# A change to a kernel

A Trainium2 kernel in Tile. Each change is traced through the code before it is run; then its result is given, and at the end why.

## The inputs

From the reference program:

~~~python
D_MODEL = 1024
BATCH = 1
SEQ = 1024
DEPTH = 1
DEC_BATCH = 8
DEC_SEQ = 1
PAST_LEN = 1024
PAGE_SIZE = 128
HEAD_DIM = 64
N_HEADS_A = D_MODEL // 128
N_KV_A = N_HEADS_A // 4
GROUP_A = N_HEADS_A // N_KV_A
CMP_BLK = 32
CMP_STRIDE = 16
SLC_BLK = 64
N_SEL = 16
WINDOW = 512
Q_BLOCK = 128
C_CONV = D_MODEL // 2
CONV_W = 31
N_MEM = 256
N_HEADS_M = 4
D_FF = ((8 * D_MODEL // 3 + 127) // 128) * 128
FFN_CONV_W = 3
ROPE_THETA = 500000.0
ROPE_DIM = HEAD_DIM // 4
EPS = 1e-6
BIG = 1e9
N_ROW_COMP = 4
Q_A_COLS = N_HEADS_A * HEAD_DIM
KV_A_COLS = 3 * 2 * N_KV_A * HEAD_DIM
GATE_A_COLS = 3 * N_HEADS_A
GLU_COLS = 2 * C_CONV
Q_M_COLS = N_HEADS_M * HEAD_DIM
MERGE_COLS = 3 * D_MODEL
IN_COLS = Q_A_COLS + KV_A_COLS + GATE_A_COLS + GLU_COLS + Q_M_COLS + MERGE_COLS
kernel_name = 'nsa_conformer_memory_hybrid_step'
~~~

The reference program's inputs, by name, type and shape:

~~~text
x_prompt: float32 [1, 1024, 1024]
x_sample: float32 [8, 1, 1024]
cache_nsa: float32 [1, 80, 128, 4, 2, 64]
cache_win: float32 [1, 8, 512, 2, 2, 64]
cache_conv: float32 [1, 8, 30, 512]
cache_ffn: float32 [1, 8, 2, 2816]
cache_mem: float32 [1, 8, 256, 2, 4, 64]
page_table: int32 [8, 8]
mem_prompt: float32 [1, 256, 1024]
norm_attn: float32 [1, 1024]
w_in: float32 [1, 1024, 5656]
q_norm: float32 [1, 64]
k_norm: float32 [1, 3, 64]
cmp_pe: float32 [1, 2, 32, 64]
w_cmp: float32 [1, 2, 32, 64, 64]
w_o_nsa: float32 [1, 512, 1024]
conv_w: float32 [1, 31, 512]
conv_b: float32 [1, 512]
conv_ln_g: float32 [1, 512]
conv_ln_b: float32 [1, 512]
w_o_conv: float32 [1, 512, 1024]
norm_mem: float32 [1, 1024]
w_mem_kv: float32 [1, 1024, 512]
mq_norm: float32 [1, 64]
mk_norm: float32 [1, 64]
w_o_mem: float32 [1, 256, 1024]
w_out: float32 [1, 1024, 1024]
norm_ffn: float32 [1, 1024]
w_ffn_up: float32 [1, 1024, 5632]
ffn_conv_w: float32 [1, 3, 2816]
ffn_conv_b: float32 [1, 2816]
w_ffn_down: float32 [1, 2816, 1024]
~~~

## The kernel

This version passes the check below. Parts that the changes do not touch are left out, as marked.

~~~python
# ... lines 1 to 3 stand in the diff
import concourse.tile as tile
from concourse import mybir
F = mybir.dt.float32
R = mybir.dt.float32r
I32 = mybir.dt.int32
AF = mybir.ActivationFunctionType
OP = mybir.AluOpType
AX = mybir.AxisListType
PSUM = bass.MemoryType.PSUM
DRAM = bass.MemoryType.DRAM
T = 1032
TS = 1024
NB = 8
TW = 344
TH = 516
TP_ = 258
# ... lines 20 to 25 left out
for _n, _w in (("na", 8), ("nf", 8), ("nm", 8), ("qg", 1), ("kc", 1), ("ks", 1), ("kw", 1), ("mq", 1), ("mk", 1),
# ... lines 27 to 33 left out
class Op:
    pass
class Plan:
    LAT = {("PE", "ACT"): 200, ("PE", "DVE"): 290, ("ACT", "DVE"): 150, ("ACT", "PE"): 280, ("DVE", "PE"): 260,
# ... lines 38 to 44 stand in the diff
        return hasattr(x, "tensor") and hasattr(x, "ap")
    def box(self, x):
        t, ap, off = x.tensor, x.ap, x.offset
# ... lines 48 to 54 stand in the diff
        return "sbuf", (p, p + ap[0][1], f, f + 1 + sum((n - 1) * abs(s) for s, n in ap[1:])), (start, end, t.name)
    def touch(self, o, name, box, tile, write):
        t = tile if tile else (box[2], box[3], name)
        for part in range(t[0] // 512, (t[1] - 1) // 512 + 1):
            l = self.acc.setdefault((name, part), [])
            for b, q, w, u in l:
                if (write or w) and q is not o:
                    if u[2] == t[2]:
                        hit = b[0] < box[1] and box[0] < b[1] and b[2] < box[3] and box[2] < b[3]
                    else:
                        hit = u[0] < t[1] and t[0] < u[1]
                    if hit:
                        o.deps[q] = o.deps.get(q, False) or (w and not write)
            if write:
                l[:] = [e for e in l if not (box[0] <= e[0][0] and e[0][1] <= box[1] and
                                             (box[2] <= e[3][0] and e[3][1] <= box[3] if e[3][2] != t[2] else
                                              box[2] <= e[0][2] and e[0][3] <= box[3]))]
            l.append((box, o, write, t))
    def record(self, eng, method, f, a, k):
# ... lines 74 to 79 stand in the diff
        if "accum_out" in k:
            outs.append(k["accum_out"])
        if method == "tensor_tensor_reduce":
            outs.append(a[7])
        ins = [x for x in list(a[1:7]) + [v for n, v in k.items() if n not in ("out", "accum_out")] if self.is_ap(x)]
        if "in_offset" in k:
            ins.append(k["in_offset"].ap)
        for x in ins:
            self.touch(o, *self.box(x), False)
# ... lines 89 to 95 stand in the diff
        o.port = self.shared(eng, method, outs, ins)
        o.alts = None
        self.new.append(o)
        return o, outs, ins
    def record_any(self, forms):
        o, outs, ins = self.record(*forms[0])
        o.alts = {}
        for eng, method, f, a, k in forms:
# ... lines 104 to 109 stand in the diff
        self.new.append(o)
    @staticmethod
    def cost(eng, method, a, k, outs, ins):
        def size(x):
# ... lines 114 to 116 left out
        aps = sum(1 for x in ins if size(x) == 1 and n > 1)
        if "dma" in method:
            x = outs[0]
            return (1040.0, 3000) if eng == "POOL" else (max(500.0, math.prod(x.shape) / 89.0), 2000)
        if eng == "PE":
# ... lines 122 to 126 left out
        if eng == "ACT":
            return 0.8333 * n + (50.0 if psum else 92.0) + 95.0 * aps + (93.0 if "accum_out" in k else 0.0), 0
        if eng == "POOL":
# ... lines 130 to 133 left out
    def shared(eng, method, outs, ins):
        if eng == "POOL":
            return "dma" not in method
        if eng != "DVE":
            return False
        big = [x for x in ins if math.prod(x.shape[1:]) > 1 or math.prod(outs[0].shape[1:]) == 1]
        n = sum(1 for x in big if bass.MemoryType.PSUM not in str(x.space))
        return n > 1 or (n == 1 and len(big) == 1 and method in ("tensor_copy", "tensor_scalar") and bass.MemoryType.PSUM not in str(outs[0].space))
    def flush(self):
        users, heaps, n = {}, {}, 0
        self.held = {"DVE": 0.0, "POOL": 0.0}
        for o in self.new:
            o.left = len(o.deps)
            for q in o.deps:
# ... lines 148 to 153 stand in the diff
            for e, l in self.wait.items():
                f = self.free.get(e, 0.0)
                l = [o for o in l if o.alts is None or self.first(e, o)]
                if not l:
                    continue
                t = max(f, min(o.ready[e] for o in l))
                l = [o for o in l if o.ready[e] <= t + SLK[e]]
                o = min(l, key=lambda o: (o.prio, o.n))
                if e in OTHER and self.port(e, o) and self.held[OTHER[e]] > t + 100.0:
                    l = [x for x in l if not self.port(e, x) and max(t, x.ready[e]) + self.ns(e, x) <= self.held[OTHER[e]] + 100.0]
                    if l:
                        o = min(l, key=lambda o: (o.prio, o.n))
# ... lines 166 to 169 left out
            for x in (o.alts or (e,)):
                self.wait[x].remove(o)
            port = self.port(e, o)
            if o.alts:
                o.eng, (o.fn, o.ns, o.lat, o.port) = e, o.alts[e]
            if port and e in OTHER:
                t = max(t, self.held[OTHER[e]])
                self.held[e] = t + o.ns
            self.done.append(o)
            o.end = self.free[e] = t + o.ns
            o.fn()
            n -= 1
            for u in users.pop(o, ()):
# ... lines 183 to 188 stand in the diff
    @staticmethod
    def ns(e, o):
        return o.alts[e][1] if o.alts else o.ns
    def enter(self, o):
        o.ready = {e: max([self.after(q, e, raw) for q, raw in o.deps.items()] or [0.0]) for e in (o.alts or (o.eng,))}
        for e in o.ready:
            self.wait.setdefault(e, []).append(o)
    def finish(self, x, o):
        t = max(self.free.get(x, 0.0), o.ready[x])
        for q in self.wait[x]:
            if q is not o and (q.prio, q.n) < (o.prio, o.n) and q.ready[x] <= t:
                t += self.ns(x, q)
        if x in OTHER and o.alts[x][3]:
            t = max(t, self.held[OTHER[x]])
        t += o.alts[x][1]
        if x == "POOL" and o.alts[x][3]:
            u = max(self.free.get("POOL", 0.0), o.ready[x], self.held["DVE"])
            apart = max(0.0, self.free.get("DVE", 0.0) - u) if self.held["DVE"] < self.free.get("DVE", 0.0) else 0.0
            mine = 0.0
            for q in self.wait.get("DVE", ()):
                if q is not o and q.ready["DVE"] <= u + o.alts[x][1]:
                    if self.port("DVE", q):
                        mine += self.ns("DVE", q)
                    elif not q.alts:
                        apart += self.ns("DVE", q)
            t += PEN * min(mine, max(0.0, o.alts[x][1] - apart))
        return t
    def first(self, e, o):
        end = self.finish(e, o)
        for x in o.alts:
            if x != e and self.finish(x, o) < end:
                return False
        return True
    def after(self, q, e, raw):
        if q.eng == e and not raw:
            return q.end
        return q.end + q.lat + self.LAT.get((q.eng, e), 200)
OTHER = {"DVE": "POOL", "POOL": "DVE"}
PEN = 1.0
class Engine:
    def __init__(self, plan, name, eng):
        self._p, self._n, self._e = plan, name, eng
    def __getattr__(self, method):
        f = getattr(self._e, method)
        if not self._p.on:
            return f
        return lambda *a, **k: self._p.record(self._n, method, f, a, k)
class Arena:
    def __init__(self, nc, words, table):
        self.nc, self.table, self.live, self.count, self.at, self.twin = nc, table, {}, 0, {}, {}
        self.base = -(-nc.sbuf_base // 32) * 32
        nc.alloc_sbuf_tensor("slab", [128, words], F)
    def tensor(self, name, shape, dtype, word):
        self.count += 1
        x = self.nc.alloc_sbuf_tensor_at(f"{name}_{self.count}", list(shape), dtype, offset=self.base + 4 * word).ap()
# ... lines 244 to 249 left out
class Scope:
    def __init__(self, arena, name):
        self.arena, self.name, self.tiles, self.turn = arena, name, {}, {}
        self.at, self.end = arena.table[name]
        self.start = self.at
        for n, x in arena.live.items():
            assert self.end <= x.start or x.end <= self.start, (name, n)
        arena.live[name] = self
    def tile(self, shape, dtype, name, bufs=1):
        l = self.tiles.setdefault(name, [])
        i = self.turn.get(name, -1) + 1
        self.turn[name] = i
        if i < bufs:
            n = math.prod(shape[1:])
            s = self.at
            self.at += -(-n // 8) * 8
            assert self.at <= self.end, (self.name, self.at - self.start)
            x = self.arena.tensor(name, shape, dtype, s)
            l.append(x)
        return l[i % min(bufs, len(l))]
    def close(self):
# ... lines 271 to 280 stand in the diff
        return self.names[name][i % len(self.names[name])]
def drain(g):
    for _ in g:
# ... lines 284 to 306 left out
LAY = {"cp": (0, 1496), "rp": (1496, 6616), "rw": (6616, 8152), "fs": (6616, 8152), "xb": (28792, 37048), "xt": (8152, 24664),
       "x4": (24664, 28792), "wp": (24664, 28792), "x2": (37048, 45304), "us": (45304, 47904), "wx": (47904, 52512),
       "v1": (52512, 53200), "fa": (37048, 42216), "g0a": (8152, 16408), "g0b": (28792, 37048), "g1a": (16408, 28792),
       "g1b": (50464, 52528), "ga": (43240, 45304), "acc": (37048, 43240), "acc0": (45824, 47904), "ra": (45304, 45824),
       "rb": (52528, 53200), "hpool": (8152, 25784), "yp": (8152, 24664),
       **{n: (25784 + a, 25784 + a + b) for n, (a, b) in _REL.items()}}
B4 = {'S': (4, 5, 6), 'PT': (2, 3, 1), 'PV': (7,), 'pj': (0,)}
# ... lines 314 to 320 stand in the diff
def _body(tc, nc, d, top):
    dp = top.enter_context(tc.tile_pool(name="dp", bufs=1, space=DRAM))
    plan = Plan()
    arena = Arena(nc, WORDS, LAY)
    plan.at = arena.at
    bank = Banks(top.enter_context(tc.tile_pool(name="psum", bufs=1, space=PSUM)))
    bank.use(pj=(0, 1), tr=(2, 3), S=(4, 5), nn=(6,), sm=(7,))
    cp, rp, rw = [Scope(arena, n) for n in ("cp", "rp", "rw")]
    act, vec, pool, pe, sp = [Engine(plan, n, e) for n, e in (("ACT", nc.scalar), ("DVE", nc.vector), ("POOL", nc.gpsimd),
                                                              ("PE", nc.tensor), ("SP", nc.sync))]
    ET = mybir.EngineType
    MANUAL = {ET.PE, ET.Activation, ET.DVE, ET.Pool}
    plan.on = True
    def table(name):
        plan.table("ACT", lambda: tc.keep_in_program_order(nc.scalar.preload_act_table_set(name)))
    def hi(e, out, in_, scale=None):
        if e == "a":
            act.activation(out, in_, AF.Copy, scale=1.0 if scale is None else scale)
        elif e == "p":
            pool.tensor_scalar(out, in_, 1.0 if scale is None else scale, 0.0, op0=OP.mult, op1=OP.add)
        elif scale is None:
# ... lines 342 to 346 left out
    def either(*forms):
        plan.record_any([(e._n, m, getattr(e._e, m), a, k) for e, m, a, k in forms])
    def hi_(out, in_, engines="ap"):
        f = {"a": (act, "activation", (out, in_, AF.Copy), dict(scale=1.0)),
# ... lines 351 to 360 left out
    def halves2(z, x, f):
        act.activation(z, f, AF.Copy, scale=V("hs"))
# ... lines 363 to 378 left out
    def add_chunk(ap, n):
        ids = []
        for k0 in range(0, n, 4):
            m = min(4, n - k0)
            ids.append((len(specs), k0, m))
            specs.append((ap[:, k0:k0 + m], m))
        return ids
    LEAD = 3
    ws = {"dma": 0, "split": 0, "engines": E0, "lead": LEAD}
# ... lines 388 to 395 left out
        plan.prio = keep
        wt_tiles[i] = t
    def w_split(i):
# ... lines 399 to 409 left out
        plan.prio = keep
    def w_get(i):
        while ws["split"] < min(i + ws["lead"], len(specs)):
            while ws["dma"] < min(ws["split"] + 3, len(specs)):
                w_dma(ws["dma"])
                ws["dma"] += 1
            w_split(ws["split"])
            ws["split"] += 1
        while ws["dma"] < min(ws["split"] + 3, len(specs)):
            w_dma(ws["dma"])
            ws["dma"] += 1
        assert ws["split"] - i <= 5
        return w_tiles[i]
    def mm3(ps, wh, wl, xh, xl, start, stop, **k):
        pe.matmul(ps, wh, xh, start=start, stop=False, **k)
        pe.matmul(ps, wh, xl, start=False, stop=False, **k)
        pe.matmul(ps, wl, xh, start=False, stop=stop, **k)
    def unit(ids, ps, X, ks):
        c, nth = 0.0, 0
        for (i, k0, n) in ids:
            mine = [k for k in range(k0, k0 + n) if k in ks]
            if not mine:
                continue
            wh, wl = w_get(i)
            for k in mine:
                xh, xl = X(k)
                mm3(ps, wh[:, k - k0], wl[:, k - k0], xh, xl, k == ks[0], k == ks[-1])
# ... lines 437 to 461 left out
    xD = dp.tile([2, 8, 128, TH], F, name="xD")
# ... lines 463 to 471 left out
            return d.wmem[m]
        return d.w_in[{"a": W_A, "b": W_B, "qm": W_QM, "q": W_Q, "kv": W_KV, "gm": W_GM}[s] + m]
    for n in order:
# ... lines 475 to 480 stand in the diff
    vec.memset(nrm, 1.0)
    tiles = [(0, 128), (128, 128), (256, 88)]
    xns = {}
# ... lines 484 to 492 left out
    for _ in range(2):
# ... lines 494 to 512 left out
    def norm_in(t, gain, hh, hl):
        x = xns.pop(t)
        ts = tiles[:3 if t < 3 else 2]
        w = sum(n for _, n in ts)
        for i, (o, n) in enumerate(ts):
            junk = xp_.tile([128, 1024], F, name="junk")
            act.activation(junk[:n], x[:n, i], AF.Square, accum_out=nrm[:n, 3 * t + i, 0:1])
        c = slice(3 * t, 3 * t + len(ts))
        rstd(nrm[:, c, 0], 1.0 / 1024, nrm[:, c, 1], nrm[:, c, 2], len(ts))
        for i, (o, n) in enumerate(ts):
            a = (x[:n, i], x[:n, i], nrm[:n, 3 * t + i, 2:3], 1.0)
            either(*[(e, "tensor_scalar", a, dict(op0=OP.mult, op1=OP.mult)) for e in (pool, vec)])
        for k in range(8):
            tr = bank(("tr", "S")[k % 2])
            for i, (o, n) in enumerate(ts):
                pe.transpose(tr[:, o:o + n], x[:n, i, k * 128:(k + 1) * 128], ident[:n, :n])
            act.activation(hh[:, k], tr[:, :w], AF.Copy, scale=V(gain, k))
# ... lines 530 to 541 left out
    def memory():
        for m in range(4):
# ... lines 544 to 546 left out
            act.activation(z[:, :256], ps[:, :256], AF.Copy)
# ... lines 548 to 562 left out
    G = gp.tile([128, 4, 30 + T], F, name="G")
    CV = [gp.tile([128, T], F, name="CV")] + [G[:, c, 30:30 + T] for c in range(3)]
# ... lines 565 to 568 left out
    def conv(c):
        plan.opt, plan.prio = True, 8e5 + c
        acc = CV[c][:, 0:TS]
# ... lines 572 to 580 left out
        plan.opt, plan.prio = False, None
# ... lines 582 to 592 left out
    def post(n, t, ps):
# ... lines 594 to 633 left out
        if s == "kv":
            o = cf(n)
            act.activation(o[:, tok(t)], ps, AF.Copy)
# ... lines 637 to 647 left out
        if s == "gm":
            o = hpool.tile([128, TW], F, name="gst", bufs=GSB)
            keep, plan.prio = plan.prio, ws.get("prio", 5e5)
            act.activation(o, ps, AF.Copy)
            sp.dma_start(gmD[m, :, tok(t)], o)
            plan.prio = keep
# ... lines 654 to 659 left out
    def project(names, touter=False):
        seq = [(n, t) for t in range(3) for n in names] if touter else [(n, t) for n in names for t in range(3)]
        for n, t in seq:
# ... lines 663 to 668 left out
            if f:
                later.append(f)
# ... lines 671 to 688 left out
    act.activation(gah[:, :, 0:24], gaw, AF.Copy)
    vec.tensor_tensor(gah[:, :, 32:56], gaw, gah[:, :, 0:24].bitcast(F), op=OP.subtract)
    gat = gp2.tile([32, T], F, name="gat")
    for t in range(3):
        ps = bank("pj")
# ... lines 694 to 697 left out
        act.activation(z[0:32], ps[32:64, :TW], AF.Copy)
        vec.tensor_tensor(gat[0:24, tok(t)], ps[0:24, :TW], z[0:24], op=OP.add)
    act.activation(gat[0:24], gat[0:24], AF.Sigmoid)
    sp.dma_start(gaD, gat[0:24])
    table("natural_log_exp_and_others")
    drain(project(["qm0", "qm1"]))
# ... lines 704 to 709 stand in the diff
        K1 = mp.tile([128, 4, 256], R, name="k1m")
        K2 = mp.tile([128, 4, 256], R, name="k2m")
        KD = arena.plain(K2)
# ... lines 713 to 732 left out
        def scores(h, ip):
            S = bank("S")
# ... lines 735 to 748 left out
        def values(h, ip):
            Pm = st.pop((h, ip))
            tr = bank("tr")
            for kt in range(2):
                for a in range(2):
                    pe.transpose(tr[:, (2 * kt + a) * 128:(2 * kt + a + 1) * 128], Pm[:, a, kt * 128:(kt + 1) * 128], ident)
            ph = mp.tile([128, 512], R, name="mph", bufs=2)
            pl = mp.tile([128, 512], R, name="mpl", bufs=2)
            hi("a", ph, tr)
            lo("v", pl, tr, ph)
            yield 450.0
            pv = bank("sm")
            for kt in range(2):
                pe.matmul(pv[:, :256], VM[:, kt, h], ph[:, kt * 256:(kt + 1) * 256], start=(kt == 0), stop=False)
                pe.matmul(pv[:, :256], VM[:, kt, h], pl[:, kt * 256:(kt + 1) * 256], start=False, stop=(kt == 1))
            z = mp.tile([64, 256], F, name="mz", bufs=1)
            act.activation(z, pv[64:128, :256], AF.Copy)
            vec.tensor_tensor(omT[(h % 2) * 64:(h % 2 + 1) * 64, h // 2, ip * 256:(ip + 1) * 256], pv[0:64, :256], z, op=OP.add)
            yield 450.0
        seq = [(h, ip) for h in range(4) for ip in range(4)]
        scores(*seq[0])
        yield 450.0
        for n, (h, ip) in enumerate(seq):
# ... lines 772 to 775 left out
            if n + 1 < len(seq):
# ... lines 777 to 822 left out
    def compress():
        kp = Scope(arena, "kc")
        wch, wcl, rtp = [], [], []
        for c in range(2):
# ... lines 827 to 836 left out
            rtp.append((kp.tile([128, 8, 256], R, name=f"rth{c}"), kp.tile([128, 8, 256], R, name=f"rtl{c}")))
# ... lines 838 to 849 left out
        raw = {}
        def load(b):
            r = kp.tile([128, 8, 256], F, name="raw", bufs=2)
# ... lines 853 to 901 left out
    def decode_prep():
# ... lines 903 to 975 left out
        vec.tensor_tensor(KCF, KCF, sw, op=OP.add)
# ... lines 977 to 1002 left out
        S = bank("S")
# ... lines 1004 to 1052 left out
    def decode():
# ... lines 1054 to 1061 left out
        raw = {}
# ... lines 1063 to 1088 left out
        S = [bank("S"), bank("S"),
# ... lines 1090 to 1136 left out
        P = kp.tile([128, 12, NB, 16], R, name="dP")
# ... lines 1138 to 1160 left out
        for b in range(NB):
            rs, rw, rm = raw.pop((1, b))
# ... lines 1163 to 1169 left out
            for t in range(12):
                pe.matmul(pv[0:16, 0:256], P[:, t, b], vS[:, t].rearrange("p x e -> p (x e)"), start=(t == 0), stop=False)
# ... lines 1172 to 1179 left out
            act.activation(zs, pv[0:16, 0:256].rearrange("p (x e) -> p x e", x=2), AF.Copy)
            act.activation(zm, pm[0:8].rearrange("p (x c e) -> p x c e", x=2, c=2), AF.Copy)
# ... lines 1182 to 1196 left out
    def side():
        page_index()
        plan.opt, plan.prio = True, 9e5
# ... lines 1200 to 1203 left out
        plan.opt, plan.prio = False, None
# ... lines 1205 to 1214 left out
    ws["engines"] = ("a", "v")
    ws["lead"] = LEAD
    def gates(m):
# ... lines 1218 to 1223 stand in the diff
    vec.memset(zero, 0.0)
    mw = q4.tile([128, 640], F, name="mw")
    mc = q4.tile([128, 8, 64], F, name="mc")
# ... lines 1227 to 1230 left out
    bank.use(**B4)
# ... lines 1232 to 1253 left out
    def build_g():
# ... lines 1255 to 1259 left out
        act.activation(GT, tr[:, 0:192].rearrange("p (i c) -> p i c", c=24), AF.Copy)
# ... lines 1261 to 1274 left out
    def unit4(g, i, hp, br):
# ... lines 1276 to 1279 left out
        P = q4.tile([128, 2, 1024 if br == "s" else 704], F, name="P" + br, bufs=2)
        st = q4.tile([128, 24], F, name="st", bufs=6)
        h = 4 * g + 2 * hp
        late = plan.prio
        plan.prio = late - AH
        for hh in range(2):
            q = qs[:, hh, i * 128:(i + 1) * 128]
            pieces = [(0, n)] if n <= 512 else [(0, n - 512), (n - 512, 512)]
            for x, (c, m) in enumerate(pieces):
                S = bank("S")
# ... lines 1290 to 1300 left out
        if br == "w":
            S = bank("S")
# ... lines 1303 to 1310 left out
        ns = 2 if br == "s" else 4
# ... lines 1312 to 1321 left out
        plan.prio = late
# ... lines 1323 to 1328 left out
        for x, grp in enumerate(groups):
# ... lines 1330 to 1334 left out
            for y, kt in enumerate(grp):
                c = 640 if kt == "c" else kt * 128
                for hh in range(2):
                    pe.transpose(tr[:w, (2 * y + hh) * 128:(2 * y + hh + 1) * 128], P[:, hh, c:c + w], ident)
            ng[0] += 1
            if PG[ng[0] % len(PG)] == "p" and w == 128:
                pf = P[:, :, grp[0] * 128:(grp[-1] + 1) * 128].rearrange("p h (y k) -> p y h k", k=128)
# ... lines 1342 to 1356 left out
        if br == "s":
            oT = q4.tile([128, 128], F, name="oT", bufs=OTB)
            z = q4.tile([64, 256], F, name="ez")
            act.activation(z, pv[64:128], AF.Copy)
# ... lines 1361 to 1363 left out
    plan.opt, plan.prio = True, 9e5
    ws["engines"] = W4
    ws["prio"] = FP
    for m in range(GM1, 24):
        gates(m)
    plan.opt, plan.prio = False, None
# ... lines 1370 to 1382 left out
    p0 = plan.count + 1000.0
    for n, (g, i, hp, br) in enumerate(keys4):
        if (i, br) == (ORD[3], "w"):
            plan.prio = p0 + n + BP
            if hp == 0:
                build_q(g, 1)
            elif g == 0:
                build_q(1, 0)
        if (g, i, hp, br) == (1, ORD[0], 0, "w"):
            plan.prio = p0 + n - 6.0
            build_k(1, 1)
            build_k(1, 0)
        plan.prio = p0 + n
# ... lines 1396 to 1401 stand in the diff
    oM = [e1.tile([128, 2, T], R, name=f"oM{x}") for x in range(2)]
    oN = [e1.tile([128, 4, T], R, name=f"oN{x}") for x in range(2)]
    for x, (X, src_) in enumerate([((oC[0][:, c], oC[1][:, c]), cnD[c]) for c in range(4)] +
# ... lines 1405 to 1416 left out
    ws.pop("prio")
    hpool.close()
    bank.use(pj=(0, 1, 2, 3, 4, 5), ss=(6, 7))
# ... lines 1420 to 1431 left out
    for n, (m, (br, X, k0, ks)) in enumerate(seq5):
# ... lines 1433 to 1436 left out
        for t in range(3):
            ps = pj()
            drain(unit(wo_ids[m], ps[:, :TW], lambda k: (X[0][:, k - k0, tok(t)], X[1][:, k - k0, tok(t)]), ks))
# ... lines 1440 to 1443 left out
            else:
# ... lines 1445 to 1447 left out
                pool.tensor_tensor(yf, yf, z, op=OP.add)
                if br == 0:
                    hi("a", Y[0][:, m, tok(t)], yf)
# ... lines 1451 to 1456 stand in the diff
        for q in range(2):
            sp.dma_start(X2[h][:, 4 * q:4 * q + 4], d.xT[h, :, 4 * q:4 * q + 4])
    table("natural_log_exp_and_others")
    pieces = [slice(x * TP_, (x + 1) * TP_) for x in range(2)]
    XB = {n: [xb.tile([128, 4, TH], R, name=f"B{n}{x}") for x in "hl"] for n in "12"}
    defer = []
    def split(X, z, n):
        split_(X[0][n], X[1][n], z)
    def ffn_rstd(ss):
        y0 = wp.tile([128, TH], F, name="y0_")
        ty = wp.tile([128, TH], F, name="ty_")
        for x in range(2):
            rstd(ss[x][:, :TP_], 1.0 / 1024, y0[:, pieces[x]], ty[:, pieces[x]], TP_)
# ... lines 1470 to 1480 left out
    for h in range(2):
        ss = [bank("ss") for x in range(2)]
        for m in range(8):
            for x in range(2):
                ps = pj()
                cols = slice(h * TH + x * TP_, h * TH + (x + 1) * TP_)
                drain(unit(wout_ids[h][m], ps[:, :TP_], lambda k: (Y[0][:, k, cols], Y[1][:, k, cols]), range(8)))
                run_defer()
                z = X2[h][:, m, pieces[x]]
                vec.tensor_tensor(z, z, ps[:, :TP_], op=OP.add)
                sq = wp.tile([128, TP_], F, name="sq_", bufs=3)
                sh = wp.tile([128, TP_], R, name="sqh_", bufs=3)
                sl = wp.tile([128, TP_], R, name="sql_", bufs=3)
# ... lines 1494 to 1496 left out
                def sums(m=m, ss=ss[x], sh=sh, sl=sl):
                    pe.matmul(ss[:, :TP_], ones, sh, start=(m == 0), stop=False)
                    pe.matmul(ss[:, :TP_], ones, sl, start=False, stop=(m == 7))
                defer.append(sums)
            sp.dma_start(xD[h, m], X2[h][:, m])
            if h:
                act.activation(X2[1][:, m], X2[1][:, m], AF.Copy, scale=V("nf", m))
# ... lines 1504 to 1508 left out
        if h == 0:
            ty0 = ffn_rstd(ss)
            for k in range(8):
                def one(k=k):
                    split(XB["12"[k // 4]], ffn_z(0, k, ty0), (slice(None), k % 4))
# ... lines 1514 to 1519 stand in the diff
    t2_ = arena.tensor("t2", [128, 4, TH], F, arena.at[XB["3"][1].tensor.name][0])
    uS = [us.tile([128, 2 + T], F, name=f"uS{i}") for i in range(2)]
    ty1 = ffn_rstd(ss)
    wst = {"raw": 0, "prep": 0, "slot": 0}
    raws, slot = {}, {}
    s1t = [wx.tile([128, 512], F, name="s1"), us.tile([128, 512], F, name="s1")]
    rawt = [wx.tile([128, 1024], F, name=f"raw{i}") for i in range(4)]
    NU = 22
# ... lines 1528 to 1541 stand in the diff
            return
        raws[n] = {}
        for i in range(2):
            t = rawt[(2 * n + i) % 4].rearrange("p (c m) -> p c m", m=128)
            sp.dma_start(t, d.wup[(22 if u[0] == "v" else 0) + 2 * u[1] + i])
            for j in range(2):
                raws[n][i, j] = t[:, 4 * j:4 * j + 4]
    def add(out, x, y, op):
        two_(out, x, y, op)
    def w_prep(j):
        n, p = seq[j]
        if n not in raws:
            raw_load(n)
        r = raws[n]
        k = r[0, 0].shape[1]
        s1 = (s1t[n % 2] if n < NU else s1t[0][:, n % 2 * 256:])[:, :k * 128].rearrange("p (c m) -> p c m", m=128)
        if p == "6":
            add(s1, r[1, 0], r[1, 1], OP.add)
# ... lines 1560 to 1567 stand in the diff
        if units[n][0] == "d":
            i = wst["slot"]
            wst["slot"] += 1
            i, q = i // 2, i % 2 * 2
        else:
            i, q = wst["slot"] // 2, 0
            wst["slot"] += 2
        if i not in slot:
            slot[i] = [rp.tile([128, 4, 128], R, name=nm, bufs=5) for nm in ("wh", "wl")]
        h, l = [x[:, q:q + k] for x in slot[i]]
        split_(h, l, src_)
        w_tiles["s", j] = (h, l)
    def product(j, B, lead):
        n, p = seq[j]
        while wst["prep"] < min(j + lead + 1, len(seq)):
            w_prep(wst["prep"])
            wst["prep"] += 1
# ... lines 1585 to 1600 stand in the diff
    sp.dma_start(FS, d.cffn)
    v11 = v1.tile([128, TH], F, name="v11")
    vS = {(0, 0): v11, (0, 1): fs.tile([128, TH], F, name="v12")}
    gA = {}
# ... lines 1605 to 1620 left out
    def up_product(j):
        n, p = seq[j]
        kind, pr = units[n]
        for x, ps in product(j, XB, UPL):
            def out(i, h):
                if kind == "u":
                    return uS[i][:, 2 + h * TH + x * TP_:2 + h * TH + (x + 1) * TP_]
                return vS[i, h][:, pieces[x]]
            if p in "167":
                act.activation(out(*{"1": (0, 0), "6": (0, 1), "7": (1, 1)}[p]), ps, AF.Copy)
            elif p in "235":
                o = out(*{"2": (0, 0), "3": (0, 1), "5": (1, 1)}[p])
                vec.tensor_tensor(o, o, ps, op=OP.add)
            elif kind == "u":
                act.activation(out(1, 0), ps, AF.Copy)
# ... lines 1636 to 1640 left out
        if kind == "v":
            for q, i, h in (("3", 0, 0), ("3", 0, 1), ("5", 1, 1)):
                if p == q:
                    a = gA[2 * pr + i][:, h * TH:(h + 1) * TH]
# ... lines 1645 to 1654 left out
    def norm1(p):
        for k in range(4):
            t2, a, b = t2_[:, k], Z1[:, k], Z1[:, k + 4]
            if p == 0:
                two_(a, a, ty1, OP.mult)
                two_(t2, a, Z0[:, k], OP.add)
                split(XB["6"], t2, A_ + (k,))
            elif p == 1:
                split(XB["7"], a, A_ + (k,))
                two_(b, b, ty1, OP.mult)
            elif p == 2:
                sub(Z0[:, k + 4], Z0[:, k + 4], t2)
                split(XB["4"], Z0[:, k + 4], A_ + (k,))
# ... lines 1668 to 1670 left out
            else:
                split(XB["3"], b, A_ + (k,))
# ... lines 1673 to 1675 left out
    XB["4"] = [x4.tile([128, 4, TH], R, name=f"B4{x}") for x in "hl"]
    late = {(1, "1"): 1, (0, "6"): 2, (1, "6"): 3, (0, "7"): 4}
    table("gelu_apprx_tanh_and_others")
    def g_load(g, part):
        c0, n = dgroups[g]
        k = n // 2
        sp.dma_start((rB if part else rA)[:, :k], gD[c0 + part * k:c0 + (part + 1) * k].rearrange("c p t -> p c t"))
    nup = 7 * NU
    for j in range(nup):
# ... lines 1685 to 1689 left out
        if seq[j] in late:
            norm1(late[seq[j]])
        if seq[j] == (0, "7"):
            xs.close()
            fa = Scope(arena, "fa")
            vS[1, 1] = fa.tile([128, TH], F, name="v22")
# ... lines 1696 to 1700 left out
    S_ = {n: Scope(arena, n) for n in ("g0a", "g0b", "g1a", "g1b", "fs", "acc", "acc0", "ra", "rb")}
    rB = S_["g0b"].tile([128, 2, T], F, name="rB")
    tmp = S_["fs"].tile([128, 2, TH], F, name="tmp")
    acc = [S_["acc0"].tile([128, T], F, name=f"acc{m}") for m in range(2)] + [S_["acc"].tile([128, T], F, name=f"acc{m}") for m in range(2, 8)]
    xr = [S_[n].tile([128, TH], F, name="xr") for n in ("ra", "rb")]
    GB = [{}, {}]
    for p, sc_ in zip("1267453", ("g0b", "g0b", "g0b", "g0a", "g0a", "g0a", "g0a")):
        GB[0][p] = [S_[sc_].tile([128, 2, TH], R, name=f"G{p}{x}") for x in "hl"]
    for p, sc_ in zip("1267453", ("g1a",) * 6 + ("g1b",)):
        GB[1][p] = [S_[sc_].tile([128, 2, TH], R, name=f"G{p}{x}") for x in "hl"]
    def g_prep(g):
        k = dgroups[g][1] // 2
        z = {(i, h): (rA, rB)[i][:, :k, h * TH:(h + 1) * TH] for i in range(2) for h in range(2)}
        n_ = (slice(None), slice(0, k))
        t_ = tmp[:, :k]
        X = GB[g % 2]
# ... lines 1717 to 1724 left out
        ad_(t_, z[0, 1], z[0, 0], OP.add)
        sp_("6", t_)
# ... lines 1727 to 1729 left out
        ad_(z[1, 0], z[1, 0], t_, OP.subtract)
        sp_("4", z[1, 0])
        yield
        ad_(z[0, 0], z[1, 1], t_, OP.subtract)
        sp_("5", z[0, 0])
        yield
        sp_("3", z[1, 1])
        yield
# ... lines 1738 to 1765 stand in the diff
                sp.dma_start(x_, xD[h, m])
                two_(acc[m][:, h * TH:(h + 1) * TH], acc[m][:, h * TH:(h + 1) * TH], x_, OP.add)
            if g == len(dgroups) - 1:
                for m in range(2 * p, 2 * p + 2):
                    for h in range(2):
                        y = slice(h * TH, (h + 1) * TH)
                        sp.dma_start(d.o_y[:, m, y], acc[m][:, y])
    plan.on = False
    with tc.manual_schedule(engines=MANUAL):
        plan.flush()
# ... lines 1776 to 1780 left out
def _constants():
    import numpy as np
# ... lines 1783 to 1785 left out
    def rope(pos):
        ang = pos.astype(f)[None, :] * inv[:, None]
        C = np.ones((64, len(pos)), f)
        S = np.zeros((64, len(pos)), f)
        C[0:8] = C[8:16] = np.cos(ang)
        S[0:8] = -np.sin(ang)
        S[8:16] = np.sin(ang)
        return C, S
    C, S = rope(np.concatenate([np.arange(1024), np.full(8, 1024)]))
    c["ropeC"], c["ropeS"] = np.concatenate([C, C]), np.concatenate([S, S])
    end = np.arange(64) * 16 + 31
    C, S = rope(end)
    c["rc"] = np.ascontiguousarray(np.stack([C, S], 1))
# ... lines 1799 to 1805 left out
    c["mc"] = np.where((end[None, None, :] <= q) & (np.arange(64) < 63)[None, None, :], f(0), big)
# ... lines 1807 to 1817 left out
def _pack(x):
    import numpy as np
    A = np.ascontiguousarray
    x = {k: np.asarray(v) for k, v in x.items()}
    o = dict(_constants())
    def chunked(w, cols):
        k = w.shape[0] // 128
        return A(w.reshape(k, 128, cols // 128, 128).transpose(2, 1, 0, 3))
    tokens = np.concatenate([x["x_prompt"][0], x["x_sample"][:, 0]], 0)
    o["xT"] = A(tokens.T.reshape(8, 128, 2, TH).transpose(2, 1, 0, 3))
    o["xN"] = A(tokens)
    o["memN"] = x["mem_prompt"][0]
    w = x["w_in"][0]
    o["wga"] = A(w[:, 1280:1304].reshape(8, 128, 24).transpose(1, 0, 2))
# ... lines 1832 to 1879 left out
def _unpack(r):
    import numpy as np
    A = np.ascontiguousarray
# ... lines 1883 to 1902 left out
        setattr(d, n, nc.dram_tensor(n, shape, F, kind="ExternalOutput").ap())
# ... lines 1904 to 1912 left out
~~~

## The check

Each version is built for the chip and then run in the instruction-level simulator with its race detector on. The run must end, and the outputs must be finite and agree with the reference within bounds. A version can fail by a data race, a semaphore race, a deadlock, NaN or inf, wrong values, a read of memory that it has not written, or a refusal by the build. The simulator fills memory that was never written with NaN and refuses most reads of bytes that still belong to an earlier tile. Tile gives a tile its slot at its first write; tiles of one tag take their slots in the order in which the code first writes them, while other ready work may be reordered; a deadlock over slots is found when the kernel is built.

## Change 1, to the kernel above

~~~diff
--- before.py
+++ after.py
@@ -1,3 +1,4 @@
+import bisect
 import math
 from contextlib import ExitStack
 import concourse.bass as bass
@@ -38,7 +39,7 @@
            ("DVE", "ACT"): 180, ("POOL", "PE"): 240, ("ACT", "ACT"): 150, ("DVE", "DVE"): 125, ("POOL", "POOL"): 100,
            ("PE", "PE"): 0}
     def __init__(self):
-        self.on, self.opt, self.prio, self.count = False, False, None, 0
+        self.on, self.opt, self.prio, self.count, self.edf = False, False, None, 0, False
         self.acc, self.new, self.wait, self.free, self.done = {}, [], {}, {}, []
     @staticmethod
     def is_ap(x):
@@ -48,7 +49,8 @@
         if bass.MemoryType.DRAM in str(x.space):
             return t.name, (0, 1, off, off + 1 + sum((n - 1) * abs(s) for s, n in ap)), None
         if t.name not in self.at:
-            return t.name, (0, 128, 0, 512), None
+            f = off % ap[0][0]
+            return t.name, (0, 128, f // 512 * 512, (f + sum((n - 1) * abs(s) for s, n in ap[1:])) // 512 * 512 + 512), None
         s0 = ap[0][0]
         start, end = self.at[t.name]
         p, f = off // s0, start + off % s0
@@ -74,6 +76,7 @@
         o = Op()
         o.eng, o.fn, o.n, o.opt = eng, (lambda: f(*a, **k)), self.count, self.opt
         o.prio = self.count if self.prio is None else self.prio
+        o.edf = self.edf and not self.opt
         self.count += 1
         o.deps = {}
         outs = [a[0] if a else k["out"]]
@@ -89,7 +92,8 @@
         for x in outs:
             self.touch(o, *self.box(x), True)
         if eng == "PE":
-            self.touch(o, "group " + a[0].tensor.name, (0, 1, 0, 1), None, k.get("start", True))
+            name, b, _ = self.box(a[0])
+            self.touch(o, "group " + name, b, None, k.get("start", True))
         if method == "activation" and a[2] not in (AF.Copy, AF.Square):
             self.touch(o, "table", (0, 1, 0, 1), None, False)
         o.ns, o.lat = self.cost(eng, method, a, k, outs, ins)
@@ -104,6 +108,7 @@
             o.alts[eng] = ((lambda f=f, a=a, k=k: f(*a, **k)),) + self.cost(eng, method, a, k, outs, ins) + (self.shared(eng, method, outs, ins),)
     def table(self, eng, fn):
         o = Op()
+        o.edf = False
         o.eng, o.fn, o.n, o.opt, o.prio, o.deps, o.ns, o.lat, o.alts, o.port = eng, fn, self.count, False, self.count, {}, 1300.0, 0, None, False
         self.count += 1
         self.touch(o, "table", (0, 1, 0, 1), None, True)
@@ -148,6 +153,7 @@
                 users.setdefault(q, []).append(o)
             if not o.left:
                 self.enter(o)
+        self.deadlines(users)
         n = len(self.new)
         while n:
             best = None
@@ -183,6 +189,34 @@
                 u.left -= 1
                 if not u.left:
                     self.enter(u)
+    def deadlines(self, users):
+        t = 0.0
+        for o in sorted((o for o in self.new if o.eng == "PE" and not o.opt), key=lambda o: (o.prio, o.n)):
+            o.due = t
+            t += o.ns
+        end = t + 20000.0
+        for o in reversed(self.new):
+            ns = min(a[1] for a in o.alts.values()) if o.alts else o.ns
+            lat = max(a[2] for a in o.alts.values()) if o.alts else o.lat
+            d = getattr(o, "due", end)
+            for u in users.get(o, ()):
+                raw = u.deps[o]
+                if u.eng == o.eng and not raw:
+                    d = min(d, u.due - ns)
+                else:
+                    d = min(d, u.due - lat - self.LAT.get((o.eng, u.eng), 200) - ns)
+            o.due = d
+        ks, ts, t = [], [], 0.0
+        for o in sorted((o for o in self.new if o.eng == "PE" and not o.opt), key=lambda o: (o.prio, o.n)):
+            t += o.ns
+            ks.append(o.prio)
+            ts.append(t)
+        for o in self.new:
+            if o.edf:
+                o.prio = o.due
+            else:
+                i = bisect.bisect_left(ks, o.prio)
+                o.prio = ts[i] if i < len(ks) else end + o.prio
     @staticmethod
     def port(e, o):
         return o.alts[e][3] if o.alts else o.port
@@ -271,10 +305,13 @@
         del self.arena.live[self.name]
 class Banks:
     def __init__(self, pool):
-        self.all = [pool.tile([128, 512], F, name=f"bank{i}") for i in range(8)]
+        self.pairs = [pool.tile([128, 2, 512], F, name=f"bank{i}") for i in range(4)]
+        self.all = [self.pairs[i // 2][:, i % 2] for i in range(8)]
         self.turn = {}
     def use(self, **names):
         self.names = {k: [self.all[i] for i in v] for k, v in names.items()}
+    def use_pairs(self, **names):
+        self.names = {k: [self.pairs[i] for i in v] for k, v in names.items()}
     def __call__(self, name):
         i = self.turn.get(name, -1) + 1
         self.turn[name] = i
@@ -314,7 +351,9 @@
 FP, GSB, OTB, CVP = 0.0, 3, 4, 8e5
 AH, BP = 2.5, 4.0
 SLK = {'PE': 30.0, 'ACT': 30.0, 'DVE': 30.0, 'POOL': 30.0, 'SP': 60.0}
+EDF = 0
 GP = (2, 5, 8, 11, 14, 17, 20)
+PAIR = [(int(x[1]), x[0]) for x in "10 11 20 60 61 50 21 70 71 30 40 51 41 31".split()]
 HE, LE, UPL, DNL = "ap", "vp", 3, 8
 ORD = (7, 6, 5, 4, 3, 2, 1, 0)
 RB, RW, TB, VB, KH = 3, 3, 2, 2, 'p'
@@ -475,6 +514,7 @@
         chunks[n] = add_chunk(src(n), 8)
     wo_ids = [add_chunk(d.wo[m], 10) for m in range(8)]
     wout_ids = [[add_chunk(d.wout[m], 8) for m in range(8)] for _ in range(2)]
+    plan.edf = EDF <= 0
     mh = xp_.tile([128, 8, 256], R, name="mh")
     ml = xp_.tile([128, 8, 256], R, name="ml")
     nrm = xp_.tile([128, 12, 3], F, name="nrm")
@@ -704,6 +744,7 @@
     drain(project(["q0", "q1", "q2", "q3", "kv2", "kv4", "kv0", "kv1", "kv3", "kv5"]))
     flush()
     gp2.close()
+    plan.edf = EDF <= 1
     oS = cp.tile([128, NB, 8], F, name="oS")
     mp = Scope(arena, "mp")
     def mem_attention():
@@ -1218,6 +1259,7 @@
         drain(project(["gm%d" % m]))
     drain(side())
     bp.close()
+    plan.edf = EDF <= 2
     oD = dp.tile([4, 128, T], F, name="oD")
     q4 = Scope(arena, "q4")
     zero = q4.tile([128, 1], F, name="zero")
@@ -1396,6 +1438,7 @@
         unit4(g, i, hp, br)
     plan.prio = None
     q4.close()
+    plan.edf = EDF <= 3
     e1, ep = Scope(arena, "e1"), Scope(arena, "ep")
     table("sigmoid_and_others")
     oC = [e1.tile([128, 4, T], R, name=f"oC{x}") for x in range(2)]
@@ -1451,6 +1494,7 @@
                     lo("v", Y[1][:, m, tok(t)], yf, Y[0][:, m, tok(t)])
     gp5.close()
     e1.close()
+    plan.edf = EDF <= 4
     xs, wp, xb, us, wx, v1 = [Scope(arena, n) for n in ("x2", "wp", "xb", "us", "wx", "v1")]
     X2 = [xs.tile([128, 8, TH], F, name=f"x2{h}") for h in range(2)]
     for h in range(2):
@@ -1514,6 +1558,7 @@
                 norm0.append(one)
     yp.close()
     rw.close()
+    plan.edf = EDF <= 5
     xt = Scope(arena, "xt")
     for n in "6753":
         XB[n] = [xt.tile([128, 4, TH], R, name=f"B{n}{x}") for x in "hl"]
@@ -1528,14 +1573,15 @@
     units = [("u", p) if v == 0 else ("v", p) for p in range(11) for v in range(2)]
     dgroups = [(0, 4), (4, 4), (8, 4), (12, 4), (16, 4), (20, 2)]
     units += [("d", j, p) for j in range(len(dgroups)) for p in range(4)]
-    PR, PD = "1267453", "1265734"
+    PR = "1267453"
     seq = [(n, p) for n in range(2) for p in "12"] + [(0, "6"), (1, "6")] + [(n, p) for n in range(2) for p in PR[3:]]
-    seq += [(n, p) for n in range(2, len(units)) for p in (PR if n < NU else PD)]
+    seq += [(n, p) for n in range(2, NU) for p in PR]
+    seq += [(n + i, p) for n in range(NU, len(units), 2) for i, p in PAIR]
     def raw_load(n):
         u = units[n]
         if u[0] == "d":
             c0, nc_ = dgroups[u[1]]
-            t = rawt[n % 2][:, :nc_ * 256].rearrange("p (c m) -> p c m", m=256)
+            t = rawt[n % 4][:, :nc_ * 256].rearrange("p (c m) -> p c m", m=256)
             sp.dma_start(t, d.wdn[u[2]][:, c0:c0 + nc_])
             k = nc_ // 2
             raws[n] = {(i, j): t[:, j * k:(j + 1) * k, i * 128:(i + 1) * 128] for i in range(2) for j in range(2)}
@@ -1560,8 +1606,9 @@
             add(r[1, 0], r[0, 0], r[1, 0], OP.subtract)
             add(r[0, 0], s1, r[0, 0], OP.subtract)
         elif p == ("7" if n < NU else "5"):
-            if n + 1 < len(units) and n + 1 not in raws:
-                raw_load(n + 1)
+            ahead = n + 1 if n < NU - 1 else n + 2
+            if ahead < len(units) and ahead not in raws:
+                raw_load(ahead)
         elif p == "3":
             add(r[0, 1], r[0, 1], r[0, 0], OP.subtract)
         src_ = {"1": r[0, 0], "2": r[0, 1], "6": r[0, 0], "5": s1, "3": r[0, 1], "7": r[1, 0], "4": r[1, 1]}[p]
@@ -1585,16 +1632,19 @@
         wh, wl = w_tiles.pop(("s", j))
         k = wh.shape[1]
         if p == "1":
-            bk[n] = {b: [bank(b) for _ in range(2)] for b in "ABC"}
+            bk[n] = {b: bank(b) for b in "ABC"}
         ps = bk[n][{"1": "A", "6": "A", "7": "A", "4": "A", "5": "B", "3": "B", "2": "C"}[p]]
         for x in range(2):
-            o = ps[x][:, :TP_]
+            o = ps[:, x, :TP_]
             for y in range(k):
                 mm3(o, wh[:, y], wl[:, y], B[p][0][:, y, pieces[x]], B[p][1][:, y, pieces[x]],
                     y == 0 and p in "152", y == k - 1 and p in "432", skip_group_check=p != "2")
-            yield x, o
+            if units[n][0] != "d":
+                yield x, o
+            elif x:
+                yield 2, ps[:, :, :TP_]
     bk = {}
-    bank.use(A=(0, 1, 2, 3), B=(4, 5), C=(6, 7))
+    bank.use_pairs(A=(0, 1), B=(2,), C=(3,))
     fs = Scope(arena, "fs")
     FS = fs.tile([128, 22, NB, 3], F, name="FS")
     UO = fs.tile([128, 22, 2], F, name="UO")
@@ -1738,28 +1788,32 @@
     g_load(0, 1)
     drain(g_prep(0))
     j = nup
+    written = set()
     for g in range(len(dgroups)):
         if g + 1 < len(dgroups):
             g_load(g + 1, 0)
             g_load(g + 1, 1)
         ahead = g_prep(g + 1) if g + 1 < len(dgroups) else iter(())
-        for p in range(4):
-            for q in range(7):
-                if p * 7 + q in GP:
-                    next(ahead, None)
-                P = seq[j][1]
-                for x, ps in product(j, {q: [v[:, :dgroups[g][1] // 2] for v in w] for q, w in GB[g % 2].items()}, DNL):
-                    def o(i, h):
-                        return acc[2 * p + i][:, h * TH + x * TP_:h * TH + (x + 1) * TP_]
-                    t_ = {"1": ((0, 0),), "2": ((0, 0),), "6": ((0, 1),), "7": ((1, 1),), "4": ((1, 0),), "5": ((1, 1),), "3": ((0, 1),)}[P]
-                    for i, h in t_:
-                        if g == 0 and P in "1654":
-                            act.activation(o(i, h), ps, AF.Copy)
-                        else:
-                            vec.tensor_tensor(o(i, h), o(i, h), ps, op=OP.add)
-                j += 1
-            if p == 3:
+        left = {p: 7 for p in range(4)}
+        for i28 in range(28):
+            if i28 in GP:
+                next(ahead, None)
+            n, P = seq[j]
+            p = units[n][2]
+            for _, ps in product(j, {q: [v[:, :dgroups[g][1] // 2] for v in w] for q, w in GB[g % 2].items()}, DNL):
+                i, h = {"1": (0, 0), "2": (0, 0), "6": (0, 1), "7": (1, 1), "4": (1, 0), "5": (1, 1), "3": (0, 1)}[P]
+                o = acc[2 * p + i][:, h * TH:(h + 1) * TH].rearrange("p (x t) -> p x t", x=2)
+                if (p, i, h) not in written:
+                    written.add((p, i, h))
+                    act.activation(o, ps, AF.Copy)
+                else:
+                    vec.tensor_tensor(o, o, ps, op=OP.add)
+            j += 1
+            left[p] -= 1
+            if i28 == 26:
                 drain(ahead)
+            if left[p]:
+                continue
             if 0 < g < 5:
                 m, h = 2 * p + (g - 1) // 2, (g - 1) % 2
                 x_ = xr[p % 2]
~~~

### Trace

1. Hunks in order.
- `import bisect`; `self.edf`; `o.edf` on each op and on `table`.
- `box`: tensors not in the arena (PSUM) get a 512-word column range instead of the fixed 0..512.
- `record`: the PE "group" key uses that box.
- `deadlines(users)`: rewrites `o.prio` before the scheduling loop.
- `Banks`: four tiles [128, 2, 512] instead of eight [128, 512]; `use_pairs`.
- `EDF`, `PAIR`, and `plan.edf = EDF <= n` at seven places.
- `seq`: the down units run in interleaved pairs. `raw_load` of a down unit uses `rawt[n % 4]`.
- `w_prep`: `ahead = n + 1 if n < NU - 1 else n + 2`.
- `product`: pair banks, one yield per down product. A=(0, 1), B=(2,), C=(3,).
- Down loop: 28 steps, a `written` set, a `left` count, two-bank evacuation.

2. PSUM space and views. Each tile is 2*512*4 = 4096 bytes, four of them 16384 bytes, exactly the 16 KiB per partition. `self.pairs[i // 2][:, i % 2]` starts at word 0 or 512, so each old bank is still a full 2 KiB bank, and a matmul of 258 columns stays in one. Closed.

3. Does the tracker still see bank conflicts? For bank 5, `off % ap[0][0]` = 512 with row 1024, giving range (512, 1024), part 1. For `ps[:, :, :TP_]` the last word is 512+257 = 769, so the range is (0, 1024), entered in parts 0 and 1. A later matmul into either half hits that read. The pruning removes only entries fully covered by the new write, so a half write keeps a full-width read. Partition offsets are multiples of 1024 and vanish in the modulus. Closed.

4. The group key: `self.touch(o, "group " + name, b, ...)` is split per bank as before. Besides, every PE output is a write touch on its whole bank, so accumulation order in a bank is kept by that touch alone.

5. Can `deadlines` break an order? It changes only `o.prio`; an op enters `wait` only when `o.left` is zero. `u.due` exists for each user because the walk is reversed and users are recorded later. `u.deps[o]` exists by the construction of `users`. Priorities choose among ready ops only, so no wait cycle comes from it. Table loads keep their "table" touches against activations. Closed.

6. Down products in pairs. Unit 0's order: 1 2 6 5 7 3 4. Unit 1's order: 1 6 2 7 5 4 3. A takes 1, 6, 7, 4 in both. B takes 5 then 3: positions 5 and 9 for unit 0, 11 and 13 for unit 1, so the shared pair 2 is free before the second `start`. C takes only 2, at positions 2 and 6. A alternates pairs 0 and 1. `start` on "1", "5", "2" clears each bank separately. The intermediate reads are ordered against the next accumulate by step 3. Closed.

7. First writes of `acc`. Unit 0: 1→(0,0), 6→(0,1), 5→(1,1), 4→(1,0). Unit 1 meets 7 before 5, so (1,1) is first written by 7; `written` is keyed on (p, i, h) and copies there, then adds 5. Sums: (0,0)=M1+M2, (0,1)=(M1+M6)+(M5+M3), (1,1)=(M1+M6+M7)+M5, (1,0)=M1+M6+M7+M4. Order-independent. The output view is 516 = 2*258, matching [128, 2, 258]. A read spanning two banks by ScalarE or VectorE: the Trainium skill's advanced details page states that one instruction may read several PSUM banks. Closed.

8. Epilogue: `left[p]` reaches zero at index 10 or 13 of each pair, after that unit's last product. `g_prep(g + 1)`, exhausted by `drain(ahead)` at index 26, writes `GB[(g + 1) % 2]`, while product 27 reads `GB[g % 2]`. Closed.

9. Down weight buffers. `s1t[0][:, n % 2 * 256:]` separates the two units: 6 writes it and 5 reads it, and the next pair's 6 is prepared after this pair's last 5. In steady state n=22 at "5" loads 24 into `rawt[0]`, n=23 loads 25 into `rawt[1]`, n=24 loads 26 into `rawt[2]` after the 22/23 pair has been prepared. Closed for n from 22.

10. The transition at n=21. `NU` = 22, so the last up unit is n=21, kind "v", pair 10. Its buffers are `rawt[(2 * n + i) % 4]`: i=0 gives 42 % 4 = 2, i=1 gives 43 % 4 = 3. So r[1,0] and r[1,1] lie in `rawt[3]`.
Its order is `PR = "1267453"`. At "7", `n < NU - 1` is 21 < 21, false, so `ahead` = 23. There are 22+24 = 46 units and 23 is not in `raws`: unit 20 loaded 21 and nothing printed loads 23 earlier. `raw_load(23)` takes `rawt[23 % 4]` = `rawt[3]`, with nc_ = 4, so all 1024 words, from `d.wdn`.
Does the overwrite precede the reads? Yes: `raw_load(ahead)` is recorded inside `w_prep` before `src_ = {... "7": r[1, 0], "4": r[1, 1]}[p]` and `split_(h, l, src_)`. The views in `raws[21]` still name `rawt[3]`.

11. Is a copy taken earlier that saves it? At "6", `add(r[1, 0], r[0, 0], r[1, 0], OP.subtract)` writes its result back into `rawt[3]`, which the DMA then replaces. r[1,1] is used at "6" for s1, but "4" reads it again from `rawt[3]`. No copy.
In the old version n=21 loaded 22 into `rawt[0]`, apart from buffers 2 and 3. The up steps n → n+1 alternate {0,1} and {2,3}, so only this step collides.

12. Is it a race instead? The DMA write and the split read touch the same arena addresses, recorded write first, so the plan makes the split wait for the DMA. The bytes are ordered, initialised and finite; they are down-projection weights. Nothing there stops the build or the run.

13. Effect: products 7 and 4 of unit 21 use foreign weights. They feed v outputs (1,1) and (1,0), i.e. chunk i=1 of pair 10, all 128 channels over both token halves, since (1,1) contains M7 and (1,0) contains M7+M4. That is one of 22 gated chunks, which enters every output of the down projection. An error of full size in 1/22 of the FFN channels is far above rounding.

14. Unit 22 is then loaded on demand into `rawt[2]` by `if n not in raws`, after all of unit 21 is prepared; correct but late. No further fault found.

15. Ranking: the overwrite of `rawt[3]` is certain on every schedule because it is in record order. No build, race or deadlock fault was found before it. Forecast: the run ends with finite, wrong values.

Verdict before the run: it gives wrong values (chance of passing: 3 in 100).

### Result

The version read memory that it had not written, or went out of bounds.

~~~text
RuntimeError: Attempt to read data for sbuf tensor raw2_283_357 (id: 289) accessed memory that's potentially conflicting with
  - G3h_337_411 (line 277, 
~~~

## Trying a fix

The message says a read of `raw2` meets bytes that `G3h` now holds; line 277, where the text is cut, belongs to `G3h` and is the arena's allocation call. `wx` starts at 47904: 512 words of `s1`, then four buffers of 1024, so `rawt[2]` is 50464 to 51488. `g1b` also starts at 50464, and its two tiles cover `rawt[2]` and `rawt[3]`. With `n % 4`, unit 26 is loaded into `rawt[2]` at step 11 of group 0, `g_prep(1)` writes `G3h` by step 26, and unit 26's product 4 is prepared at step 30. Down units must therefore stay in `rawt[0]` and `rawt[1]`. In pairs, each buffer is free only after its unit's last split (4, or 3 for the odd unit), so the load moves there. This also mends step 10's overwrite.

~~~diff
--- before.py
+++ after.py
@@ -1582,5 +1582,5 @@
         if u[0] == "d":
             c0, nc_ = dgroups[u[1]]
-            t = rawt[n % 4][:, :nc_ * 256].rearrange("p (c m) -> p c m", m=256)
+            t = rawt[n % 2][:, :nc_ * 256].rearrange("p (c m) -> p c m", m=256)
             sp.dma_start(t, d.wdn[u[2]][:, c0:c0 + nc_])
             k = nc_ // 2
@@ -1606,8 +1606,8 @@
             add(r[1, 0], r[0, 0], r[1, 0], OP.subtract)
             add(r[0, 0], s1, r[0, 0], OP.subtract)
-        elif p == ("7" if n < NU else "5"):
-            ahead = n + 1 if n < NU - 1 else n + 2
-            if ahead < len(units) and ahead not in raws:
-                raw_load(ahead)
+        elif p == "7" and n < NU:
+            for ahead in range(n + 1, n + 2 if n < NU - 1 else n + 3):
+                if ahead not in raws:
+                    raw_load(ahead)
         elif p == "3":
             add(r[0, 1], r[0, 1], r[0, 0], OP.subtract)
@@ -1625,4 +1625,6 @@
         split_(h, l, src_)
         w_tiles["s", j] = (h, l)
+        if n >= NU and p == ("3" if n % 2 else "4") and n + 2 < len(units):
+            raw_load(n + 2)
     def product(j, B, lead):
         n, p = seq[j]
~~~

Down weights now end at word 50464, where `g1b` begins. Units 22 and 23 load at unit 21's product 7, when unit 20 has finished with `rawt[0]` and `rawt[1]`; unit 21 keeps 2 and 3. Each later load is recorded after the last split of the unit two before it, so the plan orders the DMA behind that read. No space is added. The remaining risk is a later fault in paired evacuation or reordering that the stopped run never reached. Chance of passing: 85 in 100.

The patched version passed the check.

The run confirms that the three hunks together pass; none was tested alone, and the patched version was not run on a chip. The patch cures the fault. It gives up the four-buffer rotation and the early load at product 5: within a pair, the next load now waits for product 4 or 3, so fewer products lie between load and first use. The closing of `wx` and the body of `sp_` stand in lines left out: that `wx` is closed before `g1b` opens follows from the assertion in `Scope`, and that `sp_("3", z[1, 1])` writes `G3h` is read from its name and from the message.

## Why change 1 failed

The deciding rule is the check's refusal of another tile's bytes, applied to the addresses that `LAY` fixes. Before the change, `n % 2` kept down weights below `g1b`, and finishing each unit before the next made a load at "5" safe, because it filled the other buffer. The outputs would be wrong on a chip too: ordering by address still lets the weights or `G3h` be overwritten before use (not run).

The trace in hindsight. Step 9 went wrong at "Closed for n from 22." The loads that it lists are right, but it tested the four buffers only against each other and assumed that they stay owned throughout the down phase. `LAY` prints `"wx": (47904, 52512)` beside `"g1b": (50464, 52528)`, and `GB[1]["3"]` is placed in `g1b`, so the old `n % 2` was a space limit. Step 8 treated `GB` as separate memory and never looked at its address.

Steps 10 to 13 do hold in the code: `raw_load(23)` writes `rawt[3]`, which unit 21 still needs. No run showed it, and the refused read came before any output comparison. Step 14's "No further fault found" and step 15's forecast that the run ends missed the fault that stopped the run. Step 1 also miscounts: the diff sets `plan.edf = EDF <= n` at six places (n = 0 to 5), not seven, which has no bearing on the result.

To carry over. When a change widens a buffer rotation in a phase whose layout reuses a region, add up the word address of every newly used buffer and compare it with the other scopes written in that phase, besides checking reuse within the rotation. An overlap is a fault where one scope's write falls between the other's write and its last read.
